# A change to a kernel

A Trainium2 kernel in raw Bass for eight cores. Each change is traced through the code before it is run; then its result is given, and at the end why.

## The inputs

From the reference program:

~~~python
D_MODEL = 1024
BATCH = 8
SEQ = 2048
DEPTH = 2
CTX_LEN = 256
GRID_W = 64
NORM_EPS = 1e-6
N_HEADS = 8
N_KV_HEADS = 2
HEAD_DIM = 64
Q_GROUP = N_HEADS // N_KV_HEADS
Q_WIDTH = N_HEADS * HEAD_DIM
KV_WIDTH = N_KV_HEADS * HEAD_DIM
ROPE_THETA = 10000.0
AXIS_PAIRS = HEAD_DIM // 4
Q_BLOCK = 128
SC_WIDTH = 256
FOURIER_GROUPS = 4
FOURIER_WIDTH = 256
FOURIER_GROUP = FOURIER_WIDTH // FOURIER_GROUPS
POOL_WINDOWS = (2, 4, 8, 16)
POOL_WIDTH = 256
POOL_GROUP = POOL_WIDTH // len(POOL_WINDOWS)
N_BRANCHES = 4
D_FF = 2816
OFF_Q = 0
OFF_K = OFF_Q + Q_WIDTH
OFF_V = OFF_K + KV_WIDTH
OFF_SC = OFF_V + KV_WIDTH
OFF_F = OFF_SC + 3 * SC_WIDTH
OFF_P = OFF_F + FOURIER_WIDTH
OFF_G = OFF_P + POOL_WIDTH
IN_WIDTH = OFF_G + N_BRANCHES * D_MODEL
def setup_inputs(seed: int = 0) -> dict:
    key = jax.random.key(seed)
    ks = jax.random.split(key, 24)
    f32 = jnp.float32
    def nrm(k, shape, scale):
        return jax.random.normal(k, shape, f32) * scale
    L, D = DEPTH, D_MODEL
    return {
        "x": nrm(ks[0], (BATCH, SEQ, D), 1.0),
        "c": nrm(ks[1], (BATCH, D), 1.0),
        "ctx": nrm(ks[2], (BATCH, CTX_LEN, D), 1.0),
        "c_ctx": nrm(ks[3], (D,), 1.0),
        "w_mod": nrm(ks[4], (L, D, 6 * D), 0.5 * D ** -0.5),
        "b_mod": nrm(ks[5], (L, 6 * D), 0.02),
        "norm1": 1.0 + nrm(ks[6], (L, D), 0.02),
        "norm2": 1.0 + nrm(ks[7], (L, D), 0.02),
        "w_in": nrm(ks[8], (L, D, IN_WIDTH), D ** -0.5),
        "conv_sc": nrm(ks[9], (L, 3, SC_WIDTH), 3 ** -0.5),
        "qk_gain": 1.0 + nrm(ks[10], (L, 2, HEAD_DIM), 0.02),
        "pool_mat": nrm(ks[11], (L, len(POOL_WINDOWS), POOL_GROUP, POOL_GROUP), POOL_GROUP ** -0.5),
        "pool_scale": 1.0 + nrm(ks[12], (L, POOL_WIDTH), 0.02),
        "w_br_attn": nrm(ks[13], (L, Q_WIDTH, D), Q_WIDTH ** -0.5),
        "w_br_sc": nrm(ks[14], (L, SC_WIDTH, D), SC_WIDTH ** -0.5),
        "w_br_f": nrm(ks[15], (L, FOURIER_WIDTH, D), FOURIER_WIDTH ** -0.5),
        "w_br_p": nrm(ks[16], (L, POOL_WIDTH, D), POOL_WIDTH ** -0.5),
        "w_out": nrm(ks[17], (L, D, D), D ** -0.5),
        "w_up": nrm(ks[18], (L, D, 2 * D_FF), D ** -0.5),
        "w_conv_ffn": nrm(ks[19], (L, 3, 2 * D_FF), 3 ** -0.5),
        "w_down": nrm(ks[20], (L, D_FF, D), D_FF ** -0.5),
        "final_norm": 1.0 + nrm(ks[21], (D,), 0.02),
    }
~~~

## The kernel

This version passes the check below. Parts that the changes do not touch are left out, as marked.

~~~python
import contextlib
import numpy as np
import ml_dtypes
import concourse.bass as bass
import concourse.mybir as mybir
from concourse.bass_utils import run_bass_kernel_spmd
F32 = mybir.dt.float32
BF16 = mybir.dt.bfloat16
AF = mybir.ActivationFunctionType
ALU = mybir.AluOpType
D = 1024
SEQ = 2048
CTX = 256
NT = SEQ + CTX
DEPTH = 2
DFF = 2816
NFF = 22
# ... lines 18 to 23 stand in the diff
    global _ns
    _off[name] = (_ns, n)
    _ns += n
_alloc("cc", 16)
_alloc("bmod", 2 * 48)
# ... lines 29 to 45 left out
def _win_cols():
    cols = []
# ... lines 48 to 68 left out
def _consts():
# ... lines 70 to 75 left out
    for p in range(128):
        half = (p // 16) % 2
# ... lines 78 to 88 left out
    for wi, w in enumerate((2, 4, 8, 16)):
        left, right = (w - 1) // 2, w // 2
        lo = np.maximum(t - left, 0)
# ... lines 92 to 124 left out
def _prep_shared(inp):
    f = lambda a: np.asarray(a, dtype=np.float32)
    cols = _win_cols()
# ... lines 128 to 139 left out
    sh["wout"] = np.ascontiguousarray(f(inp["w_out"]).reshape(DEPTH, 8, 128, 1024))
    wup = []
    for l in range(DEPTH):
        w = f(inp["w_up"][l])
        a = w[:, :DFF].reshape(D, NFF, 128)
        b = w[:, DFF:].reshape(D, NFF, 128)
        ab = np.concatenate([a, b], axis=2).reshape(D, NFF * 256)
        wup.append(_blk(ab, 256))
    sh["wup"] = np.stack(wup)
    wdn = np.zeros((DEPTH, NGRP, 128, GSZ, 1024), np.float32)
# ... lines 150 to 156 stand in the diff
    sh["rope"] = rope
    sh["dftl"] = dftl
    sh["dftc"] = dftc
    sh["identf"] = np.eye(128, dtype=np.float32)
    return sh
def _smalls(inp, b):
# ... lines 163 to 178 left out
    pm = f(inp["pool_mat"])
# ... lines 180 to 185 left out
TILE_C0 = [0, 256, 768, 1280, 1792]
TILE_W = [256, 512, 512, 512, 512]
Q_BANKS = ((0, 1), (2, 3))
NUM_BANKS, DEN_BANKS = (4, 5), (6, 7)
# ... lines 190 to 197 left out
def segments(l):
    return [(0, CTX), (CTX, SEQ)] if l < DEPTH - 1 else [(CTX, SEQ)]
def att_chunks(l):
    return [(t, j) for t in tiles_of(l) for j in range(4)]
def att_pairs(l):
    out = []
    for ci, (t, j) in enumerate(att_chunks(l)):
        kts = [0, 1] if t == 0 else list(range(2, 18)) + [0, 1]
        for n, kt in enumerate(kts):
            out.append((ci, t, j, kt, n == 0, n == len(kts) - 1))
    return out
def order():
# ... lines 210 to 214 left out
    for l in range(DEPTH):
        full = tiles_of(l)
# ... lines 217 to 223 left out
        for half in range(2):
# ... lines 225 to 252 left out
        left = list(range(24)) if l + 1 < DEPTH else []
        yield ("scores", l, 0)
        for pi, (ci, t, j, kt, first, last) in enumerate(pairs):
            if pi + 1 < len(pairs):
                yield ("scores", l, pi + 1)
            yield ("values", l, pi)
            if left and pi % 10 == 9:
                yield ("mod", l + 1, left.pop(0), Q_BANKS[pi % 2][0])
            if last:
                yield ("attend", l, ci)
        for blk in left:
            yield ("mod", l + 1, blk, None)
        for c in range(8):
            for n, t in enumerate(full):
                for i in range(4):
                    yield ("gate", l, c, t, i)
# ... lines 269 to 285 stand in the diff
        self.step = step
        self.count = 0
class Book:
    def __init__(self):
        self.events = {}
    def tick(self, line, *event):
        line.count += line.step
        self.events[event] = (line, line.count)
        return line.sem, line.step
    def at(self, *event):
        line, count = self.events.get(event, (None, 0))
        return (line.sem if line else None), count
class Ring:
    def __init__(self, n):
        self.n = n
        self.taken = 0
        self.freed = [()] * n
        self.slots = {}
    def reset(self):
        self.taken = 0
        self.freed = [()] * self.n
    def claim(self, key, *freed_by, slot=None):
        if slot is None:
            slot = self.taken % self.n
            self.taken += 1
        before = self.freed[slot]
        self.freed[slot] = freed_by
        self.slots[key] = slot
        return slot, before
    def slot(self, key):
        return self.slots.get(key, 0)
class Waiter:
# ... lines 318 to 320 left out
    def wait_ge(self, sem, count):
        if self.e is None or sem is None or count <= self.seen.get(sem.name, 0):
            return
        self.seen[sem.name] = count
        self.e.wait_ge(sem, count)
class Dry:
    def then_inc(self, sem, step):
        return self
    def matmul(self, *a, **k):
        return self
    def transpose(self, *a, **k):
        return self
    def activation(self, *a, **k):
        return self
    def tensor_tensor(self, *a, **k):
        return self
    def tensor_scalar(self, *a, **k):
        return self
    def scalar_tensor_tensor(self, *a, **k):
        return self
# ... lines 341 to 346 left out
    def dma_start(self, *a, **k):
        return self
def build_nc():
    nc = bass.Bass("TRN2", target_bir_lowering=False)
    def din(name, shape, dt=F32):
        return nc.dram_tensor(name, list(shape), dt, kind="ExternalInput").ap()
# ... lines 353 to 363 left out
    wbr_d = din("wbr", [DEPTH, 8, 128, 10, 128])
    wout_d = din("wout", [DEPTH, 8, 128, 1024])
    wup_d = din("wup", [DEPTH, NFF, 128, 8, 256])
    wdn_d = din("wdn", [DEPTH, NGRP, 128, GSZ, 1024])
    out_d = nc.dram_tensor("out", [SEQ, D], F32, kind="ExternalOutput").ap()
    es = contextlib.ExitStack()
    with es:
        def sb(name, shape, dt):
            return es.enter_context(nc.sbuf_tensor(name, list(shape), dt))
        latT = sb("latT", [128, 8, SEQ], F32)
        cxT = sb("cxT", [128, 8, CTX], F32)
# ... lines 375 to 382 stand in the diff
        modT = sb("modT", [128, DEPTH, 48, 2], F32)
        vecs = sb("vecs", [128, 2, 6, 8], F32)
# ... lines 385 to 395 stand in the diff
            return es.enter_context(nc.semaphore(name))
        const_in = [Line(semaphore(f"const_in{i}"), 16) for i in range(4)]
        x_in = [Line(semaphore(f"x_in{i}"), 16) for i in range(2)]
        weights_in = [Line(semaphore(f"weights_in{i}"), 16) for i in range(4)]
        down_in = [Line(semaphore(f"down_in{i}"), 16) for i in range(2)]
        table_in = [Line(semaphore(f"table_in{i}"), 16) for i in range(3)]
        out_done = [Line(semaphore(f"out_done{i}"), 16) for i in range(2)]
        psum_full = Line(semaphore("psum_full"), 1)
        act_wrote = Line(semaphore("act_wrote"), 1)
        dve_wrote = Line(semaphore("dve_wrote"), 1)
        pool_wrote = Line(semaphore("pool_wrote"), 1)
        lines = const_in + x_in + weights_in + down_in + table_in + out_done
        lines += [psum_full, act_wrote, dve_wrote, pool_wrote]
        book = Book()
        tick, at = book.tick, book.at
        bank = Ring(8)
        weights = Ring(4)
        tables = Ring(3)
        squares = Ring(2)
        ys = Ring(2)
        rstds = Ring(2)
        temps = Ring(2)
        probs = Ring(6)
# ... lines 419 to 425 stand in the diff
        xp = bigf[:, 0:2 * NT].rearrange("p (t c) -> p t c", t=18)
        ones = cbt[:, CB_ONES:CB_ONES + 128]
        bones = cbt[:, CB_BONES:CB_BONES + 128]
# ... lines 429 to 436 stand in the diff
            return slice(TILE_C0[t], TILE_C0[t] + TILE_W[t])
        def x_stage(g):
            return stage[:, (g % 2) * 4096:(g % 2) * 4096 + 4096].rearrange("p (t d) -> p t d", t=4)
        def weight_cols(key, half):
            w = wring[:, weights.slot(key), :].rearrange("p (k c) -> p k c", k=8)
            return w[:, :, half * 128:half * 128 + 128]
        def table(key):
            return mreg[:, tables.slot(key), :].rearrange("p (a b) -> p a b", a=2)
# ... lines 445 to 453 stand in the diff
            return big[:, kk, :] if kk < 8 else pbuf[:, kk - 8, :]
        def column(name, i):
            o = _off[name][0] + i
            return smalls[:, o:o + 1]
        def h_written(l, which, t):
            return ("h_out", l, which, t, 7)
        def tensor_program(e, w):
            def x_in_(g):
# ... lines 462 to 464 left out
                for k in range(8):
# ... lines 466 to 468 left out
                    for n in range(nt):
                        ins = e.transpose(banks[b][:, n * 128:n * 128 + 128],
                                          x_stage(g)[:, n, k * 128:k * 128 + 128], identf[:, :])
                    ins.then_inc(*tick(psum_full, "x_tr", g, k))
            def mod(l, blk, at_bank):
# ... lines 474 to 479 left out
                for half in range(2):
                    for k in range(8):
                        ins = e.matmul(banks[b][:, half * 2:half * 2 + 2], weight_cols(key, half)[:, k, :],
                                       scb[:, k, :], start=k == 0, stop=k == 7)
                ins.then_inc(*tick(psum_full, "mod_mm", l, blk))
            def norm(l, which, t):
# ... lines 486 to 494 left out
            def project(b, key, half, t):
                for k in range(8):
                    ins = e.matmul(banks[b][:, 0:TILE_W[t]], weight_cols(key, half)[:, k, :], hT[:, k, cols(t)],
                                   start=k == 0, stop=k == 7)
                return ins
            def head(l, which, j, t):
                hn = (l, which, j, t)
                W = TILE_W[t]
                key, half = (("win", l, 0), 0) if which == "k" else (("win", l, 6 + j // 2), j % 2)
# ... lines 504 to 522 left out
            def v(l, g):
# ... lines 524 to 530 left out
                for n in range(nt):
                    i = g * 4 + n
                    for k in range(8):
                        ins = e.matmul(banks[b][:, n * 128:n * 128 + 128], hT[:, k, i * 128:i * 128 + 128],
# ... lines 535 to 543 left out
            def xcs_(l, i):
# ... lines 545 to 548 left out
                for k in range(2):
                    ins = e.matmul(banks[b][:, k * 256:k * 256 + 256], big[:, 6 + k, i * 128:i * 128 + 128], bdcs,
# ... lines 551 to 577 left out
            def xp_(l, i):
# ... lines 579 to 584 left out
                for n in range(2):
                    for k in range(8):
                        ins = e.matmul(banks[b][:, n * 256:n * 256 + 256],
# ... lines 588 to 590 left out
            def band(l, ch, i0):
                lo, hi = seg_range(tile_at(i0))
# ... lines 593 to 596 left out
                for n in range(2):
# ... lines 598 to 600 left out
                    for g in range(2):
                        for q, (ii, m) in enumerate(near):
                            o = CB_BAND + ((2 * ch + g) * 5 + m) * 128
                            ins = e.matmul(banks[b][:, (n * 2 + g) * 128:(n * 2 + g) * 128 + 128],
# ... lines 605 to 607 left out
            def pm(l, ch, t):
# ... lines 609 to 616 left out
            def scores(l, pi):
                ci, t, j, kt, first, last = att_pairs(l)[pi]
# ... lines 619 to 627 left out
            def values(l, pi):
                ci, t, j, kt, first, last = att_pairs(l)[pi]
                W = TILE_W[t]
                w.wait_ge(*at("v_out", l, 4))
                for hh in range(2):
                    if first:
                        for b in (NUM_BANKS[hh], DEN_BANKS[hh]):
                            what = "num" if b in NUM_BANKS else "den"
# ... lines 636 to 643 left out
            def gate(l, c, t, i):
# ... lines 645 to 666 left out
                for kk in kks:
                    ins = e.matmul(banks[b][:, 0:W], wb[:, kk, :], branch_in(kk)[:, cols(t)], start=kk == kks[0],
                                   stop=kk == kks[-1])
                ins.then_inc(*tick(psum_full, "branch_mm", l, c, t, i))
            def out(l, c, t):
# ... lines 672 to 675 left out
                for d in range(8):
# ... lines 677 to 679 left out
                    e.matmul(banks[b][:, 0:W], wring[:, weights.slot(key), d * 128:d * 128 + 128],
                             ytp[:, yts.slot((l, c, t)), 0:W], start=True,
                             stop=True).then_inc(*tick(psum_full, "out_mm", l, c, t, d))
            def up(l, j, t):
                key = ("wup", l, j)
                w.wait_ge(*at(*key))
                w.wait_ge(*at(*h_written(l, 1, t)))
                for half in range(2):
                    b, before = bank.claim(("up", l, j, t, half), ("up_out", l, j, t, half))
# ... lines 689 to 708 stand in the diff
                    w.wait_ge(*at(*ev))
                for k in range(8):
                    w.wait_ge(*at("fin_sq", t, k))
                    e.matmul(banks[b][:, :], ones, tb[:, squares.slot(("fin", t, k)), :], start=k == 0,
                             stop=k == 7).then_inc(*tick(psum_full, "fin_sq_mm", t, k))
                for k in range(8):
# ... lines 715 to 718 left out
                    s = temps.slot(("fin", t, k))
                    for n in range(4):
                        ins = e.transpose(banks[b][:, n * 128:n * 128 + 128], tf[:, s, n * 128:n * 128 + 128],
                                          identf[:, :])
                    ins.then_inc(*tick(psum_full, "fin_tr", t, k))
            do = dict(x_in=x_in_, mod=mod, norm=norm, head=head, v=v, f=f, xcs=xcs_, dft=dft, sc=sc, xp=xp_,
                      band=band, pm=pm, scores=scores, values=values, gate=gate, out=out, up=up, down=down, fin=fin)
# ... lines 726 to 728 left out
        def scalar_program(e, w):
            def x_in_(g):
                for k in range(8):
                    w.wait_ge(*at("x_tr", g, k))
                    e.activation(out=resid(g, k), in_=banks[bank.slot(("x", g, k))][:, 0:TILE_W[g]],
                                 func=AF.Identity).then_inc(*tick(act_wrote, "x_out", g, k))
            def cond():
                o = _off["cc"][0]
                w.wait_ge(*at("smalls"))
                e.activation(out=scb[:, :, :].rearrange("p k s -> p (k s)"), in_=smalls[:, o:o + 16],
                             func=AF.Silu).then_inc(*tick(act_wrote, "cond"))
            def norm(l, which, t):
                W = TILE_W[t]
# ... lines 742 to 752 stand in the diff
                    for ev in before:
                        w.wait_ge(*at(*ev))
                    e.activation(out=tb[:, s, 0:W], in_=resid(t, k), func=AF.Square).then_inc(*tick(act_wrote, *key))
# ... lines 756 to 761 stand in the diff
                             bias=epsc[:, 0:1]).then_inc(*tick(act_wrote, "rstd_ln", l, which, t))
                w.wait_ge(*at("rstd_ln", l, which, t))
                e.activation(out=rs[:, s, 0:W], in_=rs[:, s, 0:W], func=AF.Exp,
                             scale=-0.5).then_inc(*tick(act_wrote, "rstd", l, which, t))
            def head(l, which, j, t):
                hn = (l, which, j, t)
                W = TILE_W[t]
                s, before = squares.claim(("head", hn), ("head_ss", hn))
# ... lines 770 to 772 left out
                e.activation(out=tb[:, s, 0:W], in_=banks[bank.slot(("head", hn))][:, 0:W],
                             func=AF.Square).then_inc(*tick(act_wrote, "head_sq", hn))
                s, before = rstds.claim(("head", hn), ("head_out", hn))
# ... lines 776 to 778 left out
                e.activation(out=rs[:, s, 0:W], in_=banks[bank.slot(("head_ss", hn))][:, 0:W], func=AF.Ln,
                             bias=epsc[:, 0:1]).then_inc(*tick(act_wrote, "head_ln", hn))
                w.wait_ge(*at("head_ln", hn))
                e.activation(out=rs[:, s, 0:W], in_=rs[:, s, 0:W], func=AF.Exp,
                             scale=-0.5).then_inc(*tick(act_wrote, "head_rstd", hn))
            def v(l, g):
# ... lines 785 to 791 stand in the diff
            def f(l, half, t):
                w.wait_ge(*at("f_mm", l, half, t))
                e.activation(out=big[:, 6 + half, cols(t)], in_=banks[bank.slot(("f", l, half, t))][:, 0:TILE_W[t]],
                             func=AF.Identity).then_inc(*tick(act_wrote, "f_out", l, half, t))
            def xcs_(l, i):
                w.wait_ge(*at("xcs_mm", l, i))
                e.activation(out=xcs[:, i, :, :, :].rearrange("p k s c -> p (k s c)"),
                             in_=banks[bank.slot(("xcs", l, i))][:, :],
                             func=AF.Identity).then_inc(*tick(act_wrote, "xcs_out", l, i))
            def dft(l, t):
                w.wait_ge(*at("dft_mm", l, t, seg_range(t)[1] - 1))
                for k in range(2):
                    e.activation(out=big[:, 6 + k, cols(t)], in_=banks[bank.slot(("dft", l, t, k))][:, 0:TILE_W[t]],
                                 func=AF.Identity).then_inc(*tick(act_wrote, "dft_out", l, t, k))
            def sc(l, ci, t):
# ... lines 807 to 809 left out
                e.activation(out=big[:, ci % 3, cols(t)], in_=banks[bank.slot(("sc", l, ci, t))][:, 0:TILE_W[t]],
                             func=AF.Identity).then_inc(*tick(act_wrote, "sc_out", l, ci, t))
            def xp_(l, i):
                w.wait_ge(*at("xp_mm", l, i))
                w.wait_ge(*at("sc_done", l, 1))
                e.activation(out=xp[:, i:i + 2, :].rearrange("p t c -> p (t c)"), in_=banks[bank.slot(("xp", l, i))][:, :],
                             func=AF.Identity).then_inc(*tick(act_wrote, "xp_out", l, i))
            def band(l, ch, i0):
# ... lines 818 to 820 left out
                e.activation(out=dst[0:64], in_=src[0:64, :, 0, :],
                             func=AF.Identity).then_inc(*tick(act_wrote, "band_lo", l, ch, i0))
            def pm(l, ch, t):
                w.wait_ge(*at("pm_mm", l, ch, t))
                e.activation(out=pbuf[:, ch, cols(t)], in_=banks[bank.slot(("pm", l, ch, t))][:, 0:TILE_W[t]],
                             func=AF.Identity,
                             scale=column("pscale", l * 2 + ch)).then_inc(*tick(act_wrote, "pm_out", l, ch, t))
            def values(l, pi):
                ci, t, j, kt, first, last = att_pairs(l)[pi]
                W = TILE_W[t]
                for hh in range(2):
# ... lines 832 to 835 left out
                    e.activation(out=prob((l, pi, hh))[:, 0:W], in_=banks[Q_BANKS[pi % 2][hh]][:, 0:W], func=AF.Exp,
                                 scale=0.125).then_inc(*tick(act_wrote, "exp", l, pi, hh))
            def attend(l, ci):
# ... lines 839 to 841 left out
                e.activation(out=rs[64:128, accs.slot((l, ci)), 0:W], in_=banks[NUM_BANKS[1]][64:128, 0:W],
                             func=AF.Identity).then_inc(*tick(act_wrote, "num_out", l, ci, 1))
                w.wait_ge(*at("den_out", l, ci, 0))
                e.activation(out=tf[64:128, temps.slot((l, ci)), 0:W], in_=banks[DEN_BANKS[1]][64:128, 0:W],
                             func=AF.Identity).then_inc(*tick(act_wrote, "den_out", l, ci, 1))
            def gate(l, c, t, i):
                W = TILE_W[t]
                key = (l, c, t, i)
                s, before = gates.claim(key, ("gated", *key))
                for ev in before:
                    w.wait_ge(*at(*ev))
                w.wait_ge(*at("gate_mm", *key))
                e.activation(out=tb[:, s, 0:W], in_=banks[bank.slot(("gate", *key))][:, 0:W],
# ... lines 855 to 872 stand in the diff
                    s, before = squares.claim(("fin", t, k), ("fin_sq_mm", t, k))
                    for ev in before:
# ... lines 875 to 880 stand in the diff
                w.wait_ge(*at("fin_sq_mm", t, 7))
                e.activation(out=rs[:, s, :], in_=banks[bank.slot(("fin", t))][:, :], func=AF.Ln,
                             bias=epsc[:, 0:1]).then_inc(*tick(act_wrote, "fin_ln", t))
                w.wait_ge(*at("fin_ln", t))
                e.activation(out=rs[:, s, :], in_=rs[:, s, :], func=AF.Exp,
                             scale=-0.5).then_inc(*tick(act_wrote, "fin_rstd", t))
                if t > 2:
                    w.wait_ge(*at("out_dma", t - 2))
                for k in range(8):
                    w.wait_ge(*at("fin_tr", t, k))
                    e.activation(out=x_stage(t - 1)[:, :, k * 128:k * 128 + 128],
# ... lines 892 to 898 stand in the diff
        def vector_program(e, w):
            e.memset(epsc[:, :], EPS).then_inc(*tick(dve_wrote, "eps"))
            def mod(l, blk, at_bank):
                w.wait_ge(*at("mod_mm", l, blk))
                w.wait_ge(*at("smalls"))
                b = banks[bank.slot(("mod", l, blk))]
                e.tensor_scalar(modT[:, l, blk * 2, :], b[:, 0:2], column("bmod", l * 48 + blk * 2), None, ALU.add)
                e.tensor_scalar(modT[:, l, blk * 2 + 1, :], b[:, 2:4], column("bmod", l * 48 + blk * 2 + 1), None,
                                ALU.add).then_inc(*tick(dve_wrote, "mod_out", l, blk))
            def vecs_(l):
                w.wait_ge(*at("mod_out", l, 23))
                if l:
                    w.wait_ge(*at("down_add", l - 1, NGRP - 1, 4, 7))
                for s in range(2):
                    for half, name in ((0, "norm1"), (1, "norm2")):
                        j0 = half * 3
                        o = _off[name][0] + l * 8
                        e.scalar_tensor_tensor(vecs[:, s, j0, :], modT[:, l, (j0 + 1) * 8:(j0 + 2) * 8, s], 1.0,
                                               smalls[:, o:o + 8], ALU.add, ALU.mult)
                        e.tensor_copy(vecs[:, s, j0 + 1, :], modT[:, l, j0 * 8:(j0 + 1) * 8, s])
                        ins = e.tensor_copy(vecs[:, s, j0 + 2, :], modT[:, l, (j0 + 2) * 8:(j0 + 3) * 8, s])
                ins.then_inc(*tick(dve_wrote, "vecs", l))
            def norm(l, which, t):
                W = TILE_W[t]
                s, j0 = int(t == 0), which * 3
                w.wait_ge(*at("vecs", l))
                w.wait_ge(*at("rstd", l, which, t))
                if which:
# ... lines 927 to 932 stand in the diff
                    for ev in before:
                        w.wait_ge(*at(*ev))
                    e.scalar_tensor_tensor(tf[:, n, 0:W], resid(t, k), vecs[:, s, j0, k:k + 1], r, ALU.mult,
                                           ALU.mult).then_inc(*tick(dve_wrote, "h_t", l, which, t, k))
                    w.wait_ge(*at("h_t", l, which, t, k))
                    e.tensor_scalar(hT[:, k, cols(t)], tf[:, n, 0:W], vecs[:, s, j0 + 1, k:k + 1], None,
                                    ALU.add).then_inc(*tick(dve_wrote, "h_out", l, which, t, k))
            def head(l, which, j, t):
                hn = (l, which, j, t)
                W = TILE_W[t]
                s, before = ys.claim(hn, ("head_rot", hn) if t else ("head_copy", hn), ("head_cos", hn) if t else ("head_copy", hn))
# ... lines 944 to 948 left out
                e.tensor_scalar(y, b[:, 0:W], column("qkg", l * 2 + (which == "k")), None,
                                ALU.mult).then_inc(*tick(dve_wrote, "head_y", hn))
# ... lines 951 to 955 left out
                if t:
                    rope = table(("rope", hn))
                    w.wait_ge(*at("rope", hn))
                    e.tensor_tensor(t1, y, rope[:, 0, 0:W], ALU.mult).then_inc(*tick(dve_wrote, "head_cos", hn))
# ... lines 960 to 964 left out
                    e.tensor_tensor(tf[:, m, 0:W], b[:, 0:W], rope[:, 1, 0:W],
                                    ALU.mult).then_inc(*tick(dve_wrote, "head_sin", hn))
                    w.wait_ge(*at("head_sum", hn))
                else:
                    e.tensor_copy(t1, y).then_inc(*tick(dve_wrote, "head_copy", hn))
# ... lines 970 to 975 left out
            def sc_conv(l, j):
                lo = segments(l)[0][0]
# ... lines 978 to 986 left out
            def conv3(dst, src, name, o, key):
                n = src.shape[-1]
                e.tensor_scalar(dst, src, column(name, o + 1), None,
                                ALU.mult).then_inc(*tick(dve_wrote, "conv_0", key))
                w.wait_ge(*at("conv_0", key))
                e.scalar_tensor_tensor(dst[:, 1:n], src[:, 0:n - 1], column(name, o), dst[:, 1:n], ALU.mult,
                                       ALU.add).then_inc(*tick(dve_wrote, "conv_1", key))
                w.wait_ge(*at("conv_1", key))
                return e.scalar_tensor_tensor(dst[:, 0:n - 1], src[:, 1:n], column(name, o + 2), dst[:, 0:n - 1],
                                              ALU.mult, ALU.add).then_inc(*tick(dve_wrote, "conv_2", key))
            def band(l, ch, i0):
# ... lines 998 to 1001 left out
            def attend(l, ci):
# ... lines 1003 to 1010 left out
                w.wait_ge(*at("values", l, att_pairs(l).index((ci, t, j, 1, False, True)), 1))
                e.tensor_copy(rs[0:64, n, 0:W],
                              banks[NUM_BANKS[0]][0:64, 0:W]).then_inc(*tick(dve_wrote, "num_out", l, ci, 0))
                e.tensor_copy(tf[0:64, m, 0:W],
                              banks[DEN_BANKS[0]][0:64, 0:W]).then_inc(*tick(dve_wrote, "den_out", l, ci, 0))
                w.wait_ge(*at("den_out", l, ci, 0))
                w.wait_ge(*at("den_out", l, ci, 1))
                e.reciprocal(tf[:, m, 0:W], tf[:, m, 0:W]).then_inc(*tick(dve_wrote, "den_inv", l, ci))
            def gate(l, c, t, i):
# ... lines 1020 to 1022 left out
                w.wait_ge(*at("branch_mm", *key))
# ... lines 1024 to 1028 left out
                else:
                    n, before = temps.claim(("gate", key), ("y_add", *key) if i < 3 else ("yt", l, c, t))
                    dst = tf[:, n, 0:W]
                for ev in before:
                    w.wait_ge(*at(*ev))
                e.tensor_tensor(dst, b[:, 0:W], g, ALU.mult).then_inc(*tick(dve_wrote, "gated", *key))
            def out(l, c, t):
                W = TILE_W[t]
                for d in range(8):
                    w.wait_ge(*at("out_mm", l, c, t, d))
                    if c:
                        w.wait_ge(*at("out_add", l, c - 1, t, d))
                    r = resid(t, d)
# ... lines 1042 to 1080 stand in the diff
                        w.wait_ge(*at(*ev))
                    e.scalar_tensor_tensor(tf[:, n, :], resid(t, k), column("fnorm", k),
# ... lines 1083 to 1089 stand in the diff
        def pool_program(e, w):
            def load(key, dst_of, src):
                s, before = weights.claim(key, *load_freed[key[0]](*key[1:]))
                for ev in before:
                    w.wait_ge(*at(*ev))
# ... lines 1095 to 1139 left out
            def attend(l, ci):
# ... lines 1141 to 1145 left out
                e.tensor_tensor(num, num, tf[:, temps.slot((l, ci)), 0:W],
                                ALU.mult).then_inc(*tick(pool_wrote, "att_mul", l, ci))
                w.wait_ge(*at("att_mul", l, ci))
                e.tensor_copy(big[:, j, cols(t)], num).then_inc(*tick(pool_wrote, "attended", l, ci))
            def gate(l, c, t, i):
# ... lines 1151 to 1157 left out
                if i:
# ... lines 1159 to 1161 left out
                    if i < 3:
                        if i == 2:
                            w.wait_ge(*at("y_add", l, c, t, 1))
                        e.tensor_tensor(acc, acc, part, ALU.add).then_inc(*tick(pool_wrote, "y_add", *key))
                    else:
                        w.wait_ge(*at("y_add", l, c, t, 2))
                        n, before = yts.claim((l, c, t), ("out_mm", l, c, t, 7))
                        for ev in before:
                            w.wait_ge(*at(*ev))
                        e.tensor_tensor(ytp[:, n, 0:W], acc, part,
# ... lines 1172 to 1186 stand in the diff
                if kind in do:
                    do[kind](*args)
        def sync_program(e, w):
            e.dma_start(out=cbt[:, :], in_=cb_d[:, :]).then_inc(*tick(const_in[0], "cb"))
# ... lines 1191 to 1199 left out
            def claim_table(key, freed_by):
                s, before = tables.claim(key, freed_by)
                for ev in before:
                    w.wait_ge(*at(*ev))
                return table_in[s]
            def head(l, which, j, t):
# ... lines 1206 to 1212 stand in the diff
                lo, hi = seg_range(t)
                for i in range(lo, hi):
                    key = ("dft", l, t, i)
                    line = claim_table(key, ("dft_mm", l, t, i))
# ... lines 1217 to 1220 left out
            def fin(t):
# ... lines 1222 to 1237 left out
        with nc.Block() as block:
            @block.sync
            def _(e):
                sync_program(e, Waiter(e))
            @block.tensor
            def _(e):
                tensor_program(e, Waiter(e))
            @block.scalar
            def _(e):
                scalar_program(e, Waiter(e))
            @block.vector
            def _(e):
                vector_program(e, Waiter(e))
            @block.gpsimd
            def _(e):
# ... lines 1253 to 1269 left out
~~~

## The check

Each version is built for the chip and then run in the instruction-level simulator with its race detector on. The run must end, and the outputs must be finite and agree with the reference within bounds. A version can fail by a data race, a semaphore race, a deadlock, NaN or inf, wrong values, a read of memory that it has not written, or a refusal by the build. The simulator fills memory that was never written with NaN and refuses most reads of bytes that still belong to an earlier tile.

## Change 1, to the kernel above

~~~diff
--- before.py
+++ after.py
@@ -18,6 +18,8 @@
 EPS = 1e-6
 GSZ = 4
 NGRP = 6
+GROUPS = [range(0, 3), range(3, 6), range(6, 10), range(10, 14), range(14, 18), range(18, 22)]
+GROUP_OF = [g for g, js in enumerate(GROUPS) for _ in js]
 _off = {}
 _ns = 0
 def _alloc(name, n):
@@ -150,7 +152,8 @@
     for l in range(DEPTH):
         w = f(inp["w_down"][l]).reshape(NFF, 128, 1024)
         for j in range(NFF):
-            wdn[l, j // GSZ, :, j % GSZ, :] = w[j]
+            g = GROUP_OF[j]
+            wdn[l, g, :, j - GROUPS[g][0], :] = w[j]
     sh["wdn"] = wdn
     cb, rope, dftl, dftc = _consts()
     sh["cb"] = cb
@@ -269,17 +272,36 @@
                 if n:
                     yield ("out", l, c, full[n - 1])
             yield ("out", l, c, full[-1])
-        for t in full:
-            yield ("norm", l, 1, t)
-        for g in range(NGRP):
-            for j in range(g * GSZ, min(NFF, g * GSZ + GSZ)):
-                for t in full:
-                    yield ("up", l, j, t)
-                yield ("ffn_conv", l, j)
-            for t in full:
-                yield ("down", l, g, t)
+        for step in ffn_order(l, full):
+            yield step
     for t in range(1, 5):
         yield ("fin", t)
+def ffn_order(l, full):
+    for t in full[:2]:
+        yield ("norm", l, 1, t)
+    later = list(full[2:])
+    behind = None
+    pieces, done = [], 0
+    for g, js in enumerate(GROUPS):
+        tiles = [(j, t) for j in js for t in full]
+        begun = 3
+        for n, (j, t) in enumerate(tiles):
+            yield ("up", l, j, t)
+            if later:
+                yield ("norm", l, 1, later.pop(0))
+            if behind:
+                yield ("conv", l) + behind
+            behind = (j, t)
+            if n >= begun:
+                upto = -(-len(pieces) * (n + 1 - begun) // (len(tiles) - begun))
+                for piece in pieces[done:upto]:
+                    yield ("down", l, g - 1) + piece
+                done = max(done, upto)
+        pieces, done = [(t, d) for t in full for d in range(8)], 0
+    yield ("conv", l) + behind
+    yield ("conv", l, None, None)
+    for piece in pieces:
+        yield ("down", l, NGRP - 1) + piece
 class Line:
     def __init__(self, sem, step):
         self.sem = sem
@@ -375,8 +397,9 @@
         hT = sb("hT", [128, 8, NT], BF16)
         big = sb("big", [128, 8, NT], BF16)
         pbuf = sb("pbuf", [128, 2, NT], BF16)
-        KT = sb("KT", [128, NT], BF16)
-        Vt = sb("Vt", [128, 18, 128], BF16)
+        kv = sb("kv", [128, 2 * NT], BF16)
+        KT = kv[:, 0:NT]
+        Vt = kv[:, NT:2 * NT].rearrange("p (t c) -> p t c", t=18)
         cbt = sb("cbt", [128, NCB], BF16)
         identf = sb("identf_sb", [128, 128], F32)
         smalls = sb("smalls_sb", [128, NS], F32)
@@ -385,11 +408,13 @@
         bdpm = sb("bdpm_bf", [128, 2, 128], BF16)
         scb = sb("scb", [128, 8, 2], BF16)
         wring = sb("ring", [128, 4, 2048], BF16)
-        tf = sb("tf", [128, 2, 512], F32)
-        rs = sb("rs", [128, 2, 512], F32)
+        tmp = sb("tmp", [128, 4, 512], F32)
+        tf = tmp[:, 0:2, :]
+        rs = tmp[:, 2:4, :]
         tb = sb("tb", [128, 2, 512], BF16)
-        mreg = sb("mreg", [128, 3, 1024], BF16)
-        ytp = sb("ytp", [128, 2, 512], BF16)
+        scratch = sb("scratch", [128, 4096], BF16)
+        mreg = scratch[:, 0:3072].rearrange("p (s c) -> p s c", s=3)
+        ytp = scratch[:, 3072:4096].rearrange("p (s c) -> p s c", s=2)
         epsc = sb("epsc", [128, 1], F32)
         banks = [es.enter_context(nc.psum_tensor(f"ps{i}", [128, 512], F32)) for i in range(8)]
         def semaphore(name):
@@ -419,7 +444,8 @@
         gates = squares
         accs = Ring(2)
         yts = Ring(2)
-        rings = [bank, weights, tables, squares, ys, rstds, temps, probs, accs, yts]
+        conv_ring = Ring(3)
+        rings = [bank, weights, tables, squares, ys, rstds, temps, probs, accs, yts, conv_ring]
         bigf = big[:, :, :].rearrange("p a b -> p (a b)")
         stage = bigf.bitcast(F32)
         xcs = bigf[:, 0:4 * NT].rearrange("p (t k s c) -> p t k s c", t=18, k=2, s=2)
@@ -429,8 +455,7 @@
         rot = cbt[:, CB_ROT:CB_ROT + 128]
         one1 = cbt[:, CB_ONE:CB_ONE + 128]
         bdcs = cbt[:, CB_BDCS:CB_BDCS + 256]
-        conv_a = KT[:, :]
-        conv_b = Vt[:, :, :].rearrange("p t c -> p (t c)")
+        convs = tmp[:, 0:3, :].rearrange("p a b -> p (a b)").bitcast(BF16).rearrange("p (s h c) -> p s h c", s=3, h=2)
         def resid(t, k):
             return cxT[:, k, :] if t == 0 else latT[:, k, 512 * (t - 1):512 * t]
         def cols(t):
@@ -445,9 +470,11 @@
         def prob(key):
             s = probs.slot(key)
             return mreg[:, s // 2, (s % 2) * 512:(s % 2) * 512 + 512]
-        def down_w(l, g):
-            s = (l * NGRP + g) % 2
-            return big[:, 4 + 2 * s:6 + 2 * s, :].rearrange("p a b -> p (a b)")[:, 0:GSZ * 1024]
+        def down_w(g):
+            return (kv if g % 2 == 0 else scratch)[:, 0:GSZ * 1024]
+        def act_chunk(j):
+            g = GROUP_OF[j]
+            return big[:, 4 * (g % 2) + j - GROUPS[g][0], :]
         def head_dst(l, which, j, t):
             return KT[:, cols(t)] if which == "k" else big[:, j, cols(t)]
         def branch_in(kk):
@@ -689,20 +716,19 @@
                     for ev in before:
                         w.wait_ge(*at(*ev))
                     project(b, key, half, t).then_inc(*tick(psum_full, "up_mm", l, j, t, half))
-            def down(l, g, t):
-                W = TILE_W[t]
-                njj = min(GSZ, NFF - g * GSZ)
+            def down(l, g, t, d):
+                W = TILE_W[t]
+                js = GROUPS[g]
                 w.wait_ge(*at("wdn", l, g))
-                w.wait_ge(*at("act_out", l, g * GSZ + njj - 1))
-                wt = down_w(l, g).rearrange("p (j c) -> p j c", j=GSZ)
-                for d in range(8):
-                    b, before = bank.claim(("down", l, g, t, d), ("down_add", l, g, t, d))
-                    for ev in before:
-                        w.wait_ge(*at(*ev))
-                    for jj in range(njj):
-                        ins = e.matmul(banks[b][:, 0:W], wt[:, jj, d * 128:d * 128 + 128], big[:, jj, cols(t)],
-                                       start=jj == 0, stop=jj == njj - 1)
-                    ins.then_inc(*tick(psum_full, "down_mm", l, g, t, d))
+                w.wait_ge(*at("act_out", l, js[-1], t))
+                wt = down_w(g).rearrange("p (j c) -> p j c", j=GSZ)
+                b, before = bank.claim(("down", l, g, t, d), ("down_add", l, g, t, d))
+                for ev in before:
+                    w.wait_ge(*at(*ev))
+                for n, j in enumerate(js):
+                    ins = e.matmul(banks[b][:, 0:W], wt[:, n, d * 128:d * 128 + 128], act_chunk(j)[:, cols(t)],
+                                   start=n == 0, stop=j == js[-1])
+                ins.then_inc(*tick(psum_full, "down_mm", l, g, t, d))
             def fin(t):
                 b, before = bank.claim(("fin", t), ("fin_ln", t))
                 for ev in before:
@@ -742,11 +768,9 @@
                 if which:
                     w.wait_ge(*at("out_add", l, 7, t, 7))
                 elif l:
-                    w.wait_ge(*at("down_add", l - 1, NGRP - 1, t, 7)) if t else None
+                    w.wait_ge(*at("down_add", l - 1, NGRP - 1, t, 7))
                 else:
                     w.wait_ge(*at("x_out", t, 7))
-                if l and not which and t == 0:
-                    w.wait_ge(*at("down_add", l - 1, NGRP - 1, 0, 7))
                 for k in range(8):
                     key = ("sq", l, which, t, k)
                     s, before = squares.claim(key, ("sq_mm", l, which, t, k))
@@ -756,6 +780,8 @@
                 s, before = rstds.claim(("norm", l, which, t), ("h_t", l, which, t, 7))
                 for ev in before:
                     w.wait_ge(*at(*ev))
+                if l and not which:
+                    w.wait_ge(*at("act_out", l - 1, NFF - 1, 4))
                 w.wait_ge(*at("sq_mm", l, which, t, 7))
                 w.wait_ge(*at("eps"))
                 e.activation(out=rs[:, s, 0:W], in_=banks[bank.slot(("norm", l, which, t))][:, 0:W], func=AF.Ln,
@@ -785,7 +811,7 @@
                 nt = 4 if g < 4 else 2
                 w.wait_ge(*at("v_mm", l, g))
                 if l:
-                    w.wait_ge(*at("act_out", l - 1, NFF - 1))
+                    w.wait_ge(*at("down_mm", l - 1, NGRP - 2, 4, 7))
                 e.activation(out=Vt[:, g * 4:g * 4 + nt, :],
                              in_=banks[bank.slot(("v", l, g))][:, 0:nt * 128].rearrange("p (t c) -> p t c", t=nt),
                              func=AF.Identity).then_inc(*tick(act_wrote, "v_out", l, g))
@@ -855,18 +881,35 @@
                              func=AF.Sigmoid).then_inc(*tick(act_wrote, "gate_sig", *key))
             def up(l, j, t):
                 if j:
-                    w.wait_ge(*at("ca_done", l, j - 1))
-                    w.wait_ge(*at("cb_done", l, j - 1))
+                    w.wait_ge(*at("conv_done", l, j - 1, t))
+                    if 0 < t < 4:
+                        w.wait_ge(*at("conv_done", l, j - 1, t + 1))
                 for half in range(2):
                     w.wait_ge(*at("up_mm", l, j, t, half))
                     e.activation(out=pbuf[:, half, cols(t)],
                                  in_=banks[bank.slot(("up", l, j, t, half))][:, 0:TILE_W[t]],
                                  func=AF.Identity).then_inc(*tick(act_wrote, "up_out", l, j, t, half))
-            def ffn_conv(l, j):
-                lo = segments(l)[0][0]
-                w.wait_ge(*at("ca_done", l, j))
-                e.activation(out=conv_a[:, lo:NT], in_=conv_a[:, lo:NT],
-                             func=AF.Silu).then_inc(*tick(act_wrote, "silu", l, j))
+            silu_left = []
+            def conv(l, j, t):
+                if j is not None:
+                    W = TILE_W[t]
+                    s, before = conv_ring.claim((l, j, t), ("act_out", l, j, t))
+                    for ev in before:
+                        w.wait_ge(*at(*ev))
+                    if j == 0:
+                        w.wait_ge(*at(*h_written(l, 1, 4)))
+                    for half in range(2):
+                        w.wait_ge(*at("up_out", l, j, t, half))
+                        e.activation(out=convs[:, s, half, 0:W], in_=pbuf[:, half, cols(t)], func=AF.Identity,
+                                     scale=column("wcf", (l * 44 + 22 * half + j) * 3 + 1)
+                                     ).then_inc(*tick(act_wrote, "conv_mid", l, j, t, half))
+                if silu_left:
+                    key = silu_left.pop()
+                    ca = convs[:, conv_ring.slot(key), 0, 0:TILE_W[key[2]]]
+                    w.wait_ge(*at("conv_a", *key))
+                    e.activation(out=ca, in_=ca, func=AF.Silu).then_inc(*tick(act_wrote, "silu", *key))
+                if j is not None:
+                    silu_left.append((l, j, t))
             def fin(t):
                 w.wait_ge(*at("down_add", DEPTH - 1, NGRP - 1, t, 7))
                 for k in range(8):
@@ -875,6 +918,7 @@
                         w.wait_ge(*at(*ev))
                     e.activation(out=tb[:, s, :], in_=resid(t, k),
                                  func=AF.Square).then_inc(*tick(act_wrote, "fin_sq", t, k))
+                w.wait_ge(*at("act_out", DEPTH - 1, NFF - 1, 4))
                 s, before = rstds.claim(("fin", t), ("fin_t", t, 7))
                 for ev in before:
                     w.wait_ge(*at(*ev))
@@ -892,7 +936,7 @@
                                  in_=banks[bank.slot(("fin_tr", t, k))][:, :].rearrange("p (s d) -> p s d", s=4),
                                  func=AF.Identity).then_inc(*tick(act_wrote, "fin_out", t, k))
             do = dict(x_in=x_in_, cond=cond, norm=norm, head=head, v=v, f=f, xcs=xcs_, dft=dft, sc=sc, xp=xp_,
-                      band=band, pm=pm, values=values, attend=attend, gate=gate, up=up, ffn_conv=ffn_conv, fin=fin)
+                      band=band, pm=pm, values=values, attend=attend, gate=gate, up=up, conv=conv, fin=fin)
             for kind, *args in order():
                 if kind in do:
                     do[kind](*args)
@@ -927,6 +971,7 @@
                     w.wait_ge(*at("gate_mm", l, 7, t, 3))
                 elif l:
                     w.wait_ge(*at("up_mm", l - 1, NFF - 1, t, 1))
+                    w.wait_ge(*at("act_out", l - 1, NFF - 1, 4))
                 r = rs[:, rstds.slot(("norm", l, which, t)), 0:W]
                 for k in range(8):
                     n, before = temps.claim(("norm", l, which, t, k), ("h_out", l, which, t, k))
@@ -1042,39 +1087,52 @@
                     e.scalar_tensor_tensor(r, banks[bank.slot(("out", l, c, t, d))][:, 0:W],
                                            vecs[:, int(t == 0), 2, d:d + 1], r, ALU.mult,
                                            ALU.add).then_inc(*tick(dve_wrote, "out_add", l, c, t, d))
-            def ffn_conv(l, j):
-                segs = segments(l)
-                lo = segs[0][0]
-                w.wait_ge(*at("up_out", l, j, 4, 1))
-                if j == 0:
-                    w.wait_ge(*at("values", l, len(att_pairs(l)) - 1, 1))
-                else:
-                    w.wait_ge(*at("act_out", l, j - 1))
-                for c0, n in segs:
-                    ins = conv3(conv_a[:, c0:c0 + n], pbuf[:, 0, c0:c0 + n], "wcf", (l * 44 + j) * 3,
-                                ("fa", l, j, c0))
-                book.events[("ca_done", l, j)] = book.events[("conv_2", ("fa", l, j, CTX))]
-                for c0, n in segs:
-                    conv3(conv_b[:, c0:c0 + n], pbuf[:, 1, c0:c0 + n], "wcf", (l * 44 + 22 + j) * 3,
-                          ("fb", l, j, c0))
-                book.events[("cb_done", l, j)] = book.events[("conv_2", ("fb", l, j, CTX))]
-                w.wait_ge(*at("cb_done", l, j))
-                w.wait_ge(*at("silu", l, j))
-                if j >= GSZ:
-                    w.wait_ge(*at("down_mm", l, j // GSZ - 1, 4, 7))
-                e.tensor_tensor(big[:, j % GSZ, lo:NT], conv_a[:, lo:NT], conv_b[:, lo:NT],
-                                ALU.mult).then_inc(*tick(dve_wrote, "act_out", l, j))
-            def down(l, g, t):
-                W = TILE_W[t]
-                for d in range(8):
-                    w.wait_ge(*at("down_mm", l, g, t, d))
-                    w.wait_ge(*at("down_add", l, g - 1, t, d) if g else at("out_add", l, 7, t, d))
-                    r = resid(t, d)
-                    e.scalar_tensor_tensor(r, banks[bank.slot(("down", l, g, t, d))][:, 0:W],
-                                           vecs[:, int(t == 0), 5, d:d + 1], r, ALU.mult,
-                                           ALU.add).then_inc(*tick(dve_wrote, "down_add", l, g, t, d))
+            act_left = []
+            def conv(l, j, t):
+                if j is not None:
+                    W, c0 = TILE_W[t], TILE_C0[t]
+                    left = int(t > 1)
+                    right = int(0 < t < 4)
+                    s = conv_ring.slot((l, j, t))
+                    for half in range(2):
+                        u = pbuf[:, half, :]
+                        c = convs[:, s, half, :]
+                        o = (l * 44 + 22 * half + j) * 3
+                        w.wait_ge(*at("conv_mid", l, j, t, half))
+                        e.scalar_tensor_tensor(c[:, 1 - left:W], u[:, c0 - left:c0 + W - 1] if left else u[:, c0:c0 + W - 1],
+                                               column("wcf", o), c[:, 1 - left:W], ALU.mult,
+                                               ALU.add).then_inc(*tick(dve_wrote, "conv_1", l, j, t, half))
+                        w.wait_ge(*at("conv_1", l, j, t, half))
+                        if right:
+                            w.wait_ge(*at("up_out", l, j, t + 1, half))
+                        what = ("conv_a", "conv_done")[half]
+                        e.scalar_tensor_tensor(c[:, 0:W - 1 + right], u[:, c0 + 1:c0 + W + right],
+                                               column("wcf", o + 2), c[:, 0:W - 1 + right], ALU.mult,
+                                               ALU.add).then_inc(*tick(dve_wrote, what, l, j, t))
+                if act_left:
+                    key = act_left.pop()
+                    kl, kj, kt = key
+                    W = TILE_W[kt]
+                    s = conv_ring.slot(key)
+                    w.wait_ge(*at("conv_done", *key))
+                    w.wait_ge(*at("silu", *key))
+                    if GROUP_OF[kj] > 1:
+                        w.wait_ge(*at("down_mm", kl, GROUP_OF[kj] - 2, 4, 7))
+                    e.tensor_tensor(act_chunk(kj)[:, cols(kt)], convs[:, s, 0, 0:W], convs[:, s, 1, 0:W],
+                                    ALU.mult).then_inc(*tick(dve_wrote, "act_out", *key))
+                if j is not None:
+                    act_left.append((l, j, t))
+            def down(l, g, t, d):
+                W = TILE_W[t]
+                w.wait_ge(*at("down_mm", l, g, t, d))
+                w.wait_ge(*at("down_add", l, g - 1, t, d) if g else at("out_add", l, 7, t, d))
+                r = resid(t, d)
+                e.scalar_tensor_tensor(r, banks[bank.slot(("down", l, g, t, d))][:, 0:W],
+                                       vecs[:, int(t == 0), 5, d:d + 1], r, ALU.mult,
+                                       ALU.add).then_inc(*tick(dve_wrote, "down_add", l, g, t, d))
             def fin(t):
                 w.wait_ge(*at("fin_rstd", t))
+                w.wait_ge(*at("act_out", DEPTH - 1, NFF - 1, 4))
                 for k in range(8):
                     n, before = temps.claim(("fin", t, k), ("fin_tr", t, k))
                     for ev in before:
@@ -1083,7 +1141,7 @@
                                            rs[:, rstds.slot(("fin", t)), :], ALU.mult,
                                            ALU.mult).then_inc(*tick(dve_wrote, "fin_t", t, k))
             do = dict(mod=mod, vecs=vecs_, norm=norm, head=head, sc_conv=sc_conv, band=band, attend=attend, gate=gate,
-                      out=out, ffn_conv=ffn_conv, down=down, fin=fin)
+                      out=out, conv=conv, down=down, fin=fin)
             for kind, *args in order():
                 if kind in do:
                     do[kind](*args)
@@ -1172,15 +1230,14 @@
                                         ALU.add).then_inc(*tick(pool_wrote, "yt", l, c, t))
             def up(l, j, t):
                 if t == tiles_of(l)[0]:
-                    if j % GSZ == 0:
-                        g = j // GSZ
-                        s = (l * NGRP + g) % 2
+                    g = GROUP_OF[j]
+                    if j == GROUPS[g][0]:
                         if g > 1:
                             w.wait_ge(*at("down_mm", l, g - 2, 4, 7))
                         else:
-                            w.wait_ge(*at("branch_mm", l, 7, 4, 3))
-                        e.dma_start(out=down_w(l, g),
-                                    in_=wdn_d[l, g].rearrange("p j c -> p (j c)")).then_inc(*tick(down_in[s], "wdn", l, g))
+                            w.wait_ge(*at("out_mm", l, 7, 4, 7))
+                        e.dma_start(out=down_w(g), in_=wdn_d[l, g].rearrange("p j c -> p (j c)")
+                                    ).then_inc(*tick(down_in[g % 2], "wdn", l, g))
                     load(("wup", l, j), full_block, wup_d[l, j].rearrange("p k c -> p (k c)"))
             do = dict(mod=mod, vecs=vecs_, head=head, f=f, sc=sc, xp=xp_, attend=attend, gate=gate, up=up)
             for kind, *args in order():
@@ -1206,7 +1263,7 @@
                 hn = (l, which, j, t)
                 if t:
                     if l and which == "k" and t == 1:
-                        w.wait_ge(*at("values", l - 1, len(att_pairs(l - 1)) - 1, 1))
+                        w.wait_ge(*at("down_mm", l - 1, NGRP - 1, 4, 7))
                     line = claim_table(("rope", hn), ("head_sin", hn))
                     e.dma_start(out=table(("rope", hn)), in_=rope_d[t - 1]).then_inc(*tick(line, "rope", hn))
             def dft(l, t):
~~~

### Trace

1. Hunks in order.
- `GROUPS`/`GROUP_OF`: six groups of 3, 3, 4, 4, 4, 4 chunks.
- `wdn` packing follows the groups.
- `order()`: the FFN is replaced by `ffn_order`, which interleaves `up`, `norm`, `conv` and `down` pieces.
- `kv` merges KT and Vt; `tmp` merges tf and rs; `scratch` merges mreg and ytp.
- `conv_ring` has 3 slots; `convs` views `tmp[:, 0:3]` as bf16.
- `down_w` becomes kv or scratch; `act_chunk` maps to big 0-3 or 4-7.
- Tensor `down` handles one (t, d) piece.
- Scalar: `norm`, `v`, `up`, new `conv` and `fin` change waits.
- Vector: `norm`, new `conv`, `down` and `fin`.
- Pool `up` issues the down-weight DMA; sync `head` changes its wait.

2. Shapes. `tmp[:, 0:3, :]` holds 1536 fp32, that is 3072 bf16, equal to 3 × 2 × 512. `kv` has 2 × 2304 = 4608 columns and `scratch` 4096; `down_w` takes 4 × 1024 = 4096, which fits both. Groups of 3 leave the fourth `wdn` slot at the zeros of `np.zeros`, and the matmuls loop only over `js`. SBUF is essentially unchanged in total, because the merges keep their sizes. These close.

3. Overlap of `convs` with the norm temporaries. Slots 0 and 1 of `convs` are both tf slots and slot 2 is rs slot 0. Norms of later tiles are now interleaved with early convs, so can a conv overwrite a norm's tf or rs? The author's guard is in scalar `conv`: `if j == 0: w.wait_ge(*at(*h_written(l, 1, 4)))`. It makes the first convs wait for event `("h_out", l, 1, 4, 7)`. That protects the bytes; whether it can be met depends on where `norm` for tile 4 stands in the same engine's stream.

4. Order of tiles. The body of `tiles_of` is left out. The printed lines fix what is needed: layer 0 has both segments, hence tiles 0 to 4. For the writes of pbuf, the passing `ffn_conv` waited only `at("up_out", l, j, 4, 1)` before reading pbuf over both segments, so tile 4 is the last of the five; layer 1 has segment (CTX, SEQ), tiles 1 to 4.

5. `ffn_order` for layer 0 by hand, `full` = 0, 1, 2, 3, 4.
- Before the loop: `norm 0`, `norm 1`; `later` = [2, 3, 4].
- n = 0: `up(0,0)`; `norm 2`; `behind` is None, so no conv; `behind` = (0,0).
- n = 1: `up(0,1)`; `norm 3`; `conv(0,0)`.
- n = 2: `up(0,2)`; `norm 4`; `conv(0,1)`.
So `conv(0,0)` stands before `norm 4` in the scalar and vector programs.

6. Scalar stream there: norm 2, up(0,1), norm 3, then `conv(0,0)`. Its claim of slot 0 has `before` = (), so no wait. Next it waits for `h_out(0,1,4,7)`. That event is ticked on `dve_wrote` by vector `norm` for t = 4, which first does `w.wait_ge(*at("rstd", l, which, t))`. That `rstd` is an `activation` in scalar `norm 4`, which comes after the waiting `conv(0,0)` in the scalar stream. The scalar engine thus waits for something that needs its own later instruction.

7. Could the wait be dropped? `Book.at` returns `(None, 0)` for an unknown event, and `Waiter.wait_ge` returns on `sem is None`. The driver lines at the end are left out. However, the passing kernel needs waits in both directions: `tensor_program` waits for scalar events and scalar waits for `x_tr`, while the block calls tensor first. The `Dry` class and `self.e is None` in the Waiter serve a recording pass. Events are therefore known when instructions are emitted.

8. Could `seen` skip it? The scalar engine would need to have waited on `dve_wrote` for an equal or higher count already. In the vector stream, `h_out(0,1,4,7)` is ticked after norm 3's events and also after `conv(0,0)`'s. Earlier scalar waits concern earlier vector events, all with smaller counts. The wait is emitted.

9. The vector side confirms it. Vector `conv(0,0)` is also ahead of vector `norm 4` and waits `conv_mid(0,0,0,half)`, ticked by the scalar activations just behind the blocked wait. So vector stands at `conv(0,0)` and cannot reach norm 4. Even with `rstd` available, the cycle scalar → vector → scalar would remain. The Trainium skill states that each engine has its own instruction stream and that ScalarE and VectorE queues are strict FIFO, so nothing bypasses the wait.

10. Layer 1 by comparison: `full` = 1, 2, 3, 4, `later` = [3, 4]; n = 0 gives norm 3; n = 1 gives norm 4 and only then `conv(0,1)`. There the guard can be met. The lead of two norms plus one per `up` suits four tiles and is one short for five.

11. Does an earlier fault precede it? Before the stop, pool issues `wdn` group 0 into kv after `out_mm(l,7,4,7)`. The attention matmuls that read KT and Vt come earlier on TensorE, whose matmuls complete in program order. Group 1 goes into scratch, whose ytp half is read by `out_mm`, the same awaited event, and whose mreg readers are earlier. Scalar `up(0,0)` and `up(0,1)` write pbuf after their `up_mm`, which follows the `branch_mm` reads on TensorE. No unordered access appears before the stop.

12. Remaining places, briefly. `up(j,t)` waits `conv_done(j-1,t)` and, for 0 < t < 4, that of t+1, which covers the left-halo reader. `act_chunk` in groups 2 and later waits for `down_mm` of two groups back. At n = 3 the previous group's last act has already been placed, at n = 1. None of these adds a fault, and none is reached in layer 0.

13. Weighing. The single finding is a circular wait in layer 0's FFN: scalar `conv(0,0)` waits for tile 4's normalised output, while tile 4's norm is behind it on both scalar and vector. It depends on no timing and holds on every schedule. The forecast is a deadlock, met before any output is stored.

Verdict before the run: it deadlocks (chance of passing: 3 in 100).

### Result

The version deadlocked.

~~~text
DeadlockException: Deadlock detected!
simulate(): machine quiescent with 5 timeline(s) still parked — deadlock:
  Core 0: ACT waits for DVE, DVE waits for ACT.
  Core 0: ACT is stuck at I-22672 (EventSemaphore, just before kernel.py:903): dve_wrote (Sem119) is 863 and must be >= 883. DVE I-29500 (TensorScalarPtr, kernel.py:1102) would add 1, but comes 1 instruction after I-29499, where DVE is stuck; 2155 more instructions would add to it.
  Core 0: DVE is stuck at I-29499 (EventSemaphore, just before kernel.py:1102): act_wrote (Sem118) is 1112 and must be >= 1113. ACT I-22673 (Activation, kernel.py:903) would add 1, but comes 1 instruction after I-22672, where ACT is stuck; 2049 more instructions would add to it.
  Core 0: PL is stuck at I-34930 (EventSemaphore, just before kernel.py:1153): psum_full (Sem117) is 2226 and must be >= 2238. PE I-8365 (Matmult, kernel.py:520) would add 1, but comes 1 instruction after I-8364, where PE is stuck; 2840 more instructions would add to it.
  Core 0: PE is stuck at I-8364 (EventSemaphore, just before kernel.py:520): act_wrote (Sem118) is 1112 and must be >= 1117. ACT I-22673 (Activation, kernel.py:903) would add 1, but comes 1 instruction after I-22672, where ACT is stuck; 2049 more instructions would add to it.
  Core 0: SP is stuck at I-226 (EventSemaphore, just before kernel.py:1268): psum_full (Sem117) is 2226 and must be >= 2688. PE I-8365 (Matmult, kernel.py:520) would add 1, but comes 1 instruction after I-8364, where PE is stuck; 2840 more instructions would add to it.
~~~

## Trying a fix

Steps 5, 6 and 9 found this. ACT needs dve_wrote 883: 863 plus four ticks of vector `conv(0,0)` and sixteen of `norm 4`. DVE needs act_wrote 1113, the first `conv_mid`. A repair must place every norm before the first `conv`, keeping the `h_written` guard.

~~~diff
--- before.py
+++ after.py
@@ -278,7 +278,8 @@
         yield ("fin", t)
 def ffn_order(l, full):
-    for t in full[:2]:
+    ahead = len(full) - 2
+    for t in full[:ahead]:
         yield ("norm", l, 1, t)
-    later = list(full[2:])
+    later = list(full[ahead:])
     behind = None
     pieces, done = [], 0
~~~

Five tiles now give three norms ahead, then `norm 3` after `up(0,0)` and `norm 4` after `up(0,1)`, just before `conv(0,0)`. Layer 1 keeps its order. No buffer or ring changes size, and each later wait points to work placed earlier. What remains is a fault behind the stop: an ordering in left-out lines across the layer boundary, where `kv`, `scratch` and `tmp` are reused. The printed waits appear to cover these, so passing is likely. Chance of passing: 85 in 100.

The patched version passed the check.

The pass confirms that placing norm 4 before `conv(0,0)` cures the deadlock; the patched version was not run on a chip. The guard stays, layer 1 keeps its order, and layer 0 gives up one interleaved norm, since norm 2 now precedes `up(0,0)`. "A repair must place every norm before the first `conv`" holds only while the guard is kept: with the convs' buffers outside `tmp`, the guard could be dropped and the norms could stay where they were.

## Why change 1 failed

The deciding rule comes from the code: a wait may not need, directly or through waits of other engines, an instruction that stands later in its own engine's stream. Before the change, `order()` yielded all of a layer's `("norm", l, 1, t)` steps before its first `up` and `ffn_conv`, and the convolutions wrote KT and Vt, not the bytes of tf and rs, so no such guard was needed. A chip would hang too (not run): ScalarE and VectorE queues are strict FIFO.

The trace in hindsight. Steps 5 and 6 decided it. One detail is false: step 11 speaks of the ytp half of `scratch`, but `scratch[:, 3072:4096]` is its last quarter; the argument there does not change. The first result settles the doubts of steps 7 and 8, which rested on left-out driver lines and on inference: the wait was emitted and not met. Step 9's second half is confirmed as well. Step 4's tile order, inferred because `tiles_of` is left out, agrees with the counts. Step 11's clean bill for earlier accesses rests partly on left-out weight and branch lines; the first run reported no race before the deadlock. The patched version gives layer 1 the order that step 10 works out, and its pass agrees with that step and with step 12, which found no further fault.

To carry over. When work is interleaved in a shared order and a guard waits for the last of a group, run the order by hand for the longest tile list and check that the awaited event's producers stand ahead of the waiting instruction on every engine involved.
